# Attention, long convolution and gated feed-forward block with modulated norms

A Trainium2 kernel in Tile, and a series of changes to it. Each change is traced through the code, then its result is given.

The kernel normalises and modulates 1024 tokens of width 1024, projects them in 128-row feature blocks, runs windowed attention and a spectral long convolution, mixes both back into the residual and ends with a gated feed-forward layer. The fp32 operands of `gemm` and of the feed-forward products are split by ScalarE and VectorE into a high and a low `F32R` part, and TensorE sums three products of the parts in PSUM. The feed-forward matrices are handled in quarter blocks with precombined sums, and `ffn_down` accumulates each product over eleven trips into four banks. Tiles come from tagged pools such as `wpool`, `self.stg` and `wa` with a fixed number of slots, and a slot passes on when the last accessor of its tile is done. The framework derives semaphore waits from tile accesses; `keep_in_program_order` and `high_priority` only steer the order of issue.

## The inputs

The reference program's inputs, by name, type and shape:

~~~text
x: float32 [1, 1024, 1024]
c: float32 [1, 1024]
ctx: float32 [1, 256, 1024]
c_ctx: float32 [1024]
w_ada: float32 [1, 1024, 6144]
b_ada: float32 [1, 6144]
norm1_g: float32 [1, 1024]
norm2_g: float32 [1, 1024]
w_in: float32 [1, 1024, 5120]
na_rpb: float32 [1, 8, 15, 31]
hy_conv_w: float32 [1, 3, 1536]
hy_conv_b: float32 [1, 1536]
hy_ffn_w1: float32 [1, 33, 64]
hy_ffn_b1: float32 [1, 64]
hy_ffn_w2: float32 [1, 64, 64]
hy_ffn_b2: float32 [1, 64]
hy_sin_freq: float32 [1, 64]
hy_ffn_w3: float32 [1, 64, 2048]
hy_bias: float32 [1, 2, 512]
w_na_o: float32 [1, 512, 1024]
w_hy_o: float32 [1, 512, 1024]
w_out: float32 [1, 1024, 1024]
ffn_w1: float32 [1, 1024, 2816]
ffn_w3: float32 [1, 1024, 2816]
ffn_w2: float32 [1, 2816, 1024]
final_g: float32 [1024]
~~~

## The kernel

This version passes the check below. Parts that the changes do not touch are left out, as marked.

~~~python
import math
from contextlib import ExitStack
import numpy as np
import concourse.bass as bass
import concourse.tile as tile
from concourse import mybir
from concourse.masks import make_identity
F32 = mybir.dt.float32
F32R = mybir.dt.float32r
AF = mybir.ActivationFunctionType
ALU = mybir.AluOpType
AX = mybir.AxisListType
PSUM = bass.MemoryType.PSUM
DRAM = bass.MemoryType.DRAM
P = 128
D = 1024
T = 1024
TC = 256
NH = 22
SIDE = 477
AHEAD = 5
WAKE = 5
EPS = 1e-6
NEG = -1e30
CLASSES = ((0, 7), (4, 3), (2, 5), (6, 1))
S2 = math.sqrt(0.5)
RPB_FRONT = 144
RPB_LEN = 784
CBASE = (0, 8, 24, 32)
COFF = (15, 7, 7, -1)
TWO_PI = 2.0 * math.pi
C1 = 6.28125
C2 = TWO_PI - C1
MAGIC = 12582912.0
PI_LO = float(np.nextafter(np.float32(math.pi), np.float32(0)))
if PI_LO > math.pi:
    PI_LO = float(np.nextafter(np.float32(PI_LO), np.float32(0)))
def _constants():
# ... lines 39 to 53 left out
    L = T
# ... lines 55 to 78 left out
def _layout(i):
    A = lambda n: np.asarray(i[n])
    C = np.ascontiguousarray
# ... lines 82 to 137 left out
def _merge(*gens):
    for _ in _merged(*gens):
        pass
class Block:
    def __init__(self, tc, a, out, dump=None):
        self.tc, self.nc, self.a, self.out = tc, tc.nc, a, out
        self.ready = {}
        self.wv = []
        self.early = {}
        self.fine = self.pinned = False
        self.left = 36
        self.yrow = {}
        self.rows_done = []
        self.ya = None
    def split(self, hi, lo, src, pin=lambda i: i):
        pin(self.nc.scalar.copy(hi, src))
        pin(self.nc.vector.tensor_sub(lo, src, hi.bitcast(F32)))
    def weights(self, pool, src, n=D, tag="w", pin=False):
        nc = self.nc
        raw = pool.tile([P, D], F32, tag=tag + "r", name=tag + "r")[:, :n]
        d = nc.sync.dma_start(raw, src)
        if pin:
            self.tc.keep_in_program_order(d)
        hi = pool.tile([P, D], F32R, tag=tag + "h", name=tag + "h")[:, :n]
        lo = pool.tile([P, D], F32R, tag=tag + "l", name=tag + "l")[:, :n]
        self.split(hi, lo, raw)
        return hi, lo
    def gemm(self, ps, w, x, nk, width=512, pos=0, pin=False):
        nc = self.nc
        (wh, wl), (xh, xl) = w, x
        n = 3 * nk
        i = 0
        for k in range(nk):
            for ww, xx in ((wl, xh), (wh, xl), (wh, xh)):
                mm = nc.tensor.matmul(ps, ww[:, k * P:(k + 1) * P], xx[:, k, pos:pos + width],
                                      start=(i == 0), stop=(i == n - 1))
                if pin:
                    self.tc.keep_in_program_order(mm)
                i += 1
    def setup(self, pool):
        nc, a = self.nc, self.a
        self.ident = pool.tile([P, P], F32, name="ident")
        make_identity(nc, self.ident)
        self.eps = pool.tile([P, 1], F32, name="eps")
        nc.vector.memset(self.eps, EPS)
        cc = pool.tile([P, 8, 2], F32, name="cc")
        nc.sync.dma_start(cc, a["cc"])
        self.cs = pool.tile([P, 16], F32, name="cs")
        pin = self.tc.keep_in_program_order
        nc.scalar.activation(self.cs, cc.rearrange("p k w -> p (k w)"), AF.Silu)
        warm = pool.tile([P, 1], F32, name="warm")
        pin(nc.scalar.activation(warm, self.eps, AF.Sqrt))
        self.ng = pool.tile([P, 2, 8], F32, name="ng")
        self.bcol = pool.tile([P, 2, 8], F32, name="bcol")
        self.cw = pool.tile([P, 12, 4], F32, name="cw")
        self.times = pool.tile([P, 8, 2], F32, name="times")
        self.mod1 = pool.tile([P, 2, 2, 8], F32, name="mod1")
        self.mod2 = pool.tile([P, 2, 8], F32, name="mod2")
    def ada_rows_of(self, pool, psf, w, cs):
        nc = self.nc
        ps = psf.tile([P, 512], F32, tag="f", name="ada_ps")
# ... lines 199 to 203 left out
        b = pool.tile([P, 256], F32, tag="msb", name="msb", bufs=2)
# ... lines 205 to 213 left out
    def rstd(self, pool, ssq, n, tag):
        nc = self.nc
        std = pool.tile([P, n], F32, tag=tag + "s", name=tag + "s")
        nc.scalar.activation(std, ssq, AF.Sqrt, bias=self.eps, scale=1.0 / D)
        r = pool.tile([P, n], F32, tag=tag, name=tag)
        nc.vector.reciprocal(r, std)
        return r
    def turned(self, psf, xs, k, pin=False):
        pt = psf.tile([P, 512], F32, tag="f", name="hT_ps")
        for j, x in enumerate(xs):
            mm = self.nc.tensor.transpose(pt[:, j * P:(j + 1) * P], x[:, k * P:(k + 1) * P], self.ident)
            if pin:
                self.tc.keep_in_program_order(mm)
        return pt
    def modulated(self, pool, psf, xs, n, mod, hi, lo, raw=None):
        for k in range(8):
            self.chunk(pool, self.turned(psf, xs, k), n, mod, hi, lo, k, raw)
    def chunk(self, pool, pt, n, mod, hi, lo, k, raw=None, pin=lambda i: i, plain=False):
        nc = self.nc
        h = raw[:, k, :] if raw is not None else pool.tile([P, 512], F32, tag="htmp", name="htmp", bufs=3)
# ... lines 234 to 240 left out
    def hidden(self, pool, wpool, h1, mp, held, late, hT, hcT, psf):
        nc, a = self.nc, self.a
        xs = []
        ssq = pool.tile([P, 10], F32, name="ssq1")
        cs = pool.tile([P, 8, 32], F32, name="csp")
        nc.vector.memset(cs, 0.0)
        nc.vector.tensor_copy(cs[:, :, 0:2], self.cs.rearrange("p (k w) -> p k w", w=2))
        sel = pool.tile([P, 2], F32, name="sel")
        nc.vector.tensor_reduce(sel, self.ident.rearrange("p (j r) -> p r j", j=4)[:, 0:2, :], axis=AX.X, op=ALU.add)
        ring = lambda name: pool.tile([P, D], F32, tag="x", name=name, bufs=8)
        def load(j):
            return nc.sync.dma_start(xs[j], a["x"][j * P:(j + 1) * P, :] if j < 8 else a["ctx"][(j - 8) * P:(j - 7) * P, :])
        def square(j, pin=lambda i: i):
            junk = pool.tile([P, D], F32, tag="junk", name="junk", bufs=1)
            pin(nc.scalar.activation(junk, xs[j], AF.Square, accum_out=ssq[:, j:j + 1]))
        def scaled(j0, n, tag, pin=lambda i: i):
            std = pool.tile([P, n], F32, tag=tag + "s", name=tag + "s")
            pin(nc.scalar.activation(std, ssq[:, j0:j0 + n], AF.Sqrt, bias=self.eps, scale=1.0 / D))
            r = pool.tile([P, n], F32, tag=tag, name=tag)
            pin(nc.vector.reciprocal(r, std))
            return r
        def times(x, r, pin=lambda i: i):
            pin(nc.vector.tensor_scalar_mul(x, x, r))
# ... lines 264 to 279 left out
        def block(k):
            if k % 2 == 0:
                w = h1.tile([P, 2, 8, 256], F32, tag="hTl" if k % 4 else "hTh", name="wada")
                blocks.extend((w[:, 0], w[:, 1]))
            inorder(nc.sync.dma_start(blocks[k].rearrange("p a b -> p (a b)"), a["w_ada1"][k]))
        def weight(i):
            raw = wraws[i]
            inorder(nc.sync.dma_start(raw, a["wv"][i]))
            raws.extend((raw[:, 0:512], raw[:, 512:D]))
            wv = [(pool if i else wpool).tile([P, D], F32R, tag=t, name=t, bufs=3 if i else 2) for t in ("wh", "wl")]
            self.wv.append([t.rearrange("p (a b) -> p a b", a=2) for t in wv])
        def split_weight(k):
            self.split(*(t[:, k % 2] for t in self.wv[k // 2]), raws[k], inorder)
# ... lines 293 to 305 left out
        awake = psf.tile([P, 512], F32, tag="f", name="awake_ps")
# ... lines 307 to 313 left out
        for k in range(8):
            if k in (3, 4):
                steps(1)
            h = pool.tile([P, 512], F32, tag="htmp", name="htmp", bufs=3)
# ... lines 318 to 354 left out
        hT.append([h1.tile([P, 8, 512], F32R, tag=n, name="hT" + n[-1]) for n in ("hTh", "hTl")])
# ... lines 356 to 387 left out
    def filter_hidden(self, pool, late, psf):
        nc, a, pin = self.nc, self.a, self.tc.keep_in_program_order
        m = pool.tile([P, 2 * P + 3], F32, name="mlp")
        nc.scalar.dma_start(m, a["mlp"])
        z = pool.tile([P, T], F32, name="feat")
        nc.scalar.dma_start(z[0:66], a["feat"])
        w1, w2, col = m[0:66, 0:P], m[:, P:2 * P], m[:, 2 * P:]
        for b, w, src in ((0, w1, z[0:66]), (1, w2, z)):
            arg = pool.tile([P, T], F32, tag="farg", name="farg", bufs=1)
            kf = pool.tile([P, T], F32, tag="fkf", name="fkf", bufs=1)
            for h in range(2):
                sl = slice(h * 512, (h + 1) * 512)
                ps = psf.tile([P, 512], F32, tag="f", name="mlp_ps")
# ... lines 401 to 420 left out
    def filters(self, pool, psf, hid, w3):
# ... lines 422 to 425 left out
        def rates_of(hf):
            r = pool.tile([P, 256], F32, tag="rates", name="rates", bufs=1)
            nc.sync.dma_start(r, a["rates"][hf].broadcast_to((P, 256)))
            return r
        def step(u, at):
            hf, o = units[u]
            c0, n2, i = o * 512 + hf * 256, 2 * at, 2 * at % 4
            if i == 0:
                made[u].append(pool.tile([P, 4, 2, 256], F32, tag="v8", name="fv"))
            v = made[u][-1]
            dec, ps = [], []
            for j in range(2):
                dec.append(pool.tile([P, 512], F32, tag="dec", name="dec", bufs=2))
# ... lines 439 to 441 left out
                ps.append(psf.tile([P, 512], F32, tag="f", name="filt_ps"))
# ... lines 443 to 457 left out
        for u, (hf, o) in enumerate(units):
            v = made[u]
            b = pool.tile([1, 256], F32, tag="hb", name="hb", bufs=1)
# ... lines 461 to 463 left out
            x = pool.tile([P, 4, 2, 256], F32, tag="v8", name="fx")
# ... lines 465 to 469 left out
            for ci in range(5):
                if ci:
                    for j, us in enumerate(spectra()):
                        k = pool.tile([P, 512], F32, tag="ks", name="ks", bufs=3)
# ... lines 474 to 485 left out
    def forward(self, pool, psf, wp, wm):
        nc = self.nc
        bs = {}
        def level2(kappa, w):
            be = math.pi * (2 * kappa + 1) / 8
            t, g = math.tan(be), math.cos(be)
            x = pool.tile([P, 2, 2, 256], F32, tag="t4", name="x2")
# ... lines 493 to 495 left out
            for k, sg in ((kappa, g), (kappa + 4, -g)):
                b = pool.tile([P, 2, 2, 256], F32, tag="b", name="b", bufs=4)
# ... lines 498 to 501 left out
        def parts():
# ... lines 503 to 509 left out
            x = pool.tile([P, 2, 256], F32, tag="t2", name="x3", bufs=2)
            nc.vector.scalar_tensor_tensor(x[:, 0], b[:, 1, 1], t, b[:, 1, 0], op0=ALU.mult, op1=ALU.add)
            nc.vector.scalar_tensor_tensor(x[:, 1], b[:, 1, 0], -t, b[:, 1, 1], op0=ALU.mult, op1=ALU.add)
            m = pool.tile([P, 2, 3, P], F32, tag="mat", name="matf")
            nc.sync.dma_start(m, self.a["dft_f"][ci])
            for j in range(2):
                av = pool.tile([P, 2, 256], F32, tag="a", name="a")
                nc.vector.scalar_tensor_tensor(av, x, -g if j else g, b[:, 0], op0=ALU.mult, op1=ALU.add)
                queue.append((m[:, j], av))
        def spectra():
            for _ in range(2):
                yield self.dft(psf, *queue.pop(0))
        return parts, spectra
    def dft(self, psf, m, v):
        nc = self.nc
        ps = psf.tile([P, 512], F32, tag="f", name="dft_ps")
# ... lines 526 to 529 left out
    def conv(self, pool, psf, psc, o, hf):
        nc = self.nc
        fl = lambda t: t.rearrange("p a b c -> p (a b c)")
        u = pool.tile([P, 8, 256], F32, tag="v8", name="u")
        nc.sync.dma_start(u, self.zd[o][hf])
        wp = pool.tile([P, 4, 2, 256], F32, tag="v8", name="wp")
        wm = pool.tile([P, 4, 2, 256], F32, tag="v8", name="wm")
# ... lines 537 to 542 left out
        def product(ci, us):
            m = pool.tile([P, 2, 3, P], F32, tag="mat", name="mati")
            nc.sync.dma_start(m, self.a["dft_i"][ci])
            ys = []
            for j in range(2):
                ks = pool.tile([P, 2, 256], F32, tag="k", name="k")
                nc.sync.dma_start(ks, self.spec[o][hf][ci][j])
                uv = us[j].rearrange("p (a b) -> p a b", a=2)
                t1 = pool.tile([P, 2, 256], F32, tag="t1", name="t1", bufs=1)
                t2 = pool.tile([P, 2, 256], F32, tag="t1b", name="t2", bufs=1)
                nc.vector.tensor_tensor(t1, uv, ks[:, 0:1, :].broadcast_to((P, 2, 256)), op=ALU.mult)
                nc.vector.tensor_tensor(t2, uv, ks[:, 1:2, :].broadcast_to((P, 2, 256)), op=ALU.mult)
                y = pool.tile([P, 2, 256], F32, tag="y", name="y")
                nc.vector.tensor_sub(y[:, 0], t1[:, 0], t2[:, 1])
                nc.vector.tensor_add(y[:, 1], t1[:, 1], t2[:, 0])
                ys.append((m[:, j], y))
            return ys
        def inverse(ys):
            pb = [self.dft(psf, *y) for y in ys]
            bp = pool.tile([P, 512], F32, tag="bp", name="bp")
            nc.scalar.copy(bp, pb[1])
            return pb[0], bp
        def combine(ci, pb, bp):
            k = CLASSES[ci][0]
            e = pool.tile([P, 2, 2, 256], F32, tag="b", name="e", bufs=4)
# ... lines 568 to 570 left out
            d = pool.tile([P, 2, 256], F32, tag="t2", name="d3", bufs=2)
# ... lines 572 to 575 left out
            if ci % 2:
                kap = k - 4
                (ea, ca), (eb, cb) = es.pop(kap), es.pop(k)
                w = pool.tile([P, 4, 2, 256], F32, tag="v8", name="wk")
                d = pool.tile([P, 2, 2, 256], F32, tag="t4", name="d2")
# ... lines 581 to 608 left out
        hx = pool.tile([P, 8, 256], F32, tag="v8", name="hx")
        nc.sync.dma_start(hx, self.hxd[o][hf])
        (w0, c0), (w2, c2) = wk[0], wk[2]
        y = pool.tile([P, 8, 256], F32, tag="v8", name="yo")
# ... lines 613 to 625 left out
        for c in range(2):
            st = self.stg.tile([P, T], F32, tag="o", name="yhT")
            for h in range(2):
                ps = psf.tile([P, 512], F32, tag="f", name="yh_ps")
# ... lines 630 to 634 left out
    def tokens(self, psc, src, n, dst):
        nc = self.nc
        for h in range((n + 3) // 4):
            m = min(4, n - 4 * h)
            ps = psc.tile([P, 512], F32, tag="c", name="tm_ps")
            for j in range(m):
                nc.tensor.transpose(ps[:, j * P:(j + 1) * P], src[:, (4 * h + j) * P:(4 * h + j + 1) * P], self.ident)
            st = self.stg.tile([P, 4, P], F32, tag="tm", name="tm")
            nc.scalar.copy(st[:, :m].rearrange("p a b -> p (a b)"), ps[:, :m * P])
            nc.gpsimd.dma_start(dst[:, 4 * h:4 * h + m], st[:, :m])
    def project(self, groups, wpool, xpool, psg, psc, psf, hT, hcT, between, then):
# ... lines 646 to 649 left out
        def half(f, w, st, ps, h):
            count[0] += 1
            pt = psg[0 if self.pinned else count[0] % 2].tile([P, 512], F32, tag="g", name="in_ps")
            ps.append(pt)
            self.gemm(pt, w, hT[h], 8, 512, 0, self.pinned)
            out(f, st, ps, h)
        def out(f, st, ps, h):
# ... lines 657 to 663 left out
            elif f < 24:
                c0, c1, c2, cb = (self.cw[:, f - 12, n:n + 1] for n in range(4))
                nc.scalar.activation(st[:, sl], pt, AF.Identity, bias=cb, scale=c1)
                def tap(d0, d1, src, c):
                    nc.vector.scalar_tensor_tensor(st[:, d0:d1], src, c, st[:, d0:d1], op0=ALU.mult, op1=ALU.add)
                with self.tc.high_priority():
                    if h == 0:
                        edge = self.stg.tile([P, 1], F32, tag="edge", name="edge")
# ... lines 672 to 681 left out
        def finish(f, w, st):
            if 4 <= f < 8:
                pc = psc.tile([P, 512], F32, tag="c", name="ctx_ps")
                self.gemm(pc[:, 0:TC], w, hcT, 8, TC)
            for t in turn:
                self.tokens(psc, *t)
            turn.clear()
            if f < 8:
                nc.gpsimd.dma_start(self.qkd[f], st)
            elif f < 24:
                g, cc = (f - 12) // 4, f % 4
                turn.append((st, 8, (self.zd[0] if g == 0 else self.hxd[g - 1])[cc // 2][:, :, (cc % 2) * P:(cc % 2 + 1) * P]))
            else:
                nc.gpsimd.dma_start(self.gd[f - 24], st)
            if 4 <= f < 8:
                sc = self.stc.tile([P, TC], F32, tag="oc", name="projc")
                nc.scalar.copy(sc, pc[:, 0:TC])
                nc.gpsimd.dma_start(self.kcd[f - 4], sc)
        def opening():
            for h, n in enumerate((4, 4, 2)):
                banks = [p.tile([P, 512], F32, tag=t, name="in_ps") for p, t in
# ... lines 703 to 713 left out
                for j, pt in enumerate(banks):
                    if j % 2 == 0:
                        pair = self.stg.tile([P, T], F32, tag="o", name="vst")
# ... lines 717 to 724 left out
        for group in groups:
# ... lines 726 to 731 left out
            sts = [self.stg.tile([P, T], F32, tag="o", name="proj") for _ in group]
            pss = [[] for _ in group]
            for h in range(2):
                for f, w, st, ps in zip(group, ws, sts, pss):
                    half(f, w, st, ps, h)
                    if self.fine:
                        if h:
                            self.left -= 1
                            finish(f, w, st)
                        yield
                if group is groups[-1] and not h:
                    then()
            if not self.fine:
                for f, w, st in zip(group, ws, sts):
                    self.left -= 1
                    finish(f, w, st)
                    yield
    def attention(self, pool, kpool, prep, psums):
        nc, a = self.nc, self.a
        pin = self.tc.keep_in_program_order
        rope = [kpool.tile([P, T], F32, name=f"rope{j}") for j in range(2)]
# ... lines 753 to 756 left out
        bias = [kpool.tile([P, 640], F32, name=f"bias{i}") for i in range(nbias)]
# ... lines 758 to 761 left out
        def turned(nm, src, sl, by_window):
            x = prep.tile([P, 512], F32, tag="raw", name=nm + "raw", bufs=2)
            nc.sync.dma_start(x, src[:, sl])
            s = prep.tile([P, 512], F32, tag="shuf", name="shuf", bufs=1)
            nc.vector.stream_shuffle(s, x, swap)
            yield x
            for y, t in ((x, rope[0]), (s, rope[1])):
                t = t[:, sl]
                if by_window:
                    t = t.rearrange("p (r c i) -> p c r i", c=4, i=16)
                    y = y.rearrange("p (c r i) -> p c r i", c=4, i=16)
                nc.vector.tensor_tensor(y, y, t, op=ALU.mult)
            nc.vector.tensor_add(x, x, s)
            yield x
        def values_of(pr):
            fs = slice(pr * P, (pr + 1) * P)
            v = pool.tile([P, 16, P], F32, tag="v", name="v", bufs=2)
            for cb in range(4):
                for r in range(4):
                    nc.gpsimd.dma_start(v[32 * r:32 * r + 32].rearrange("p (a b) f -> p a b f", b=4)[:, :, cb, :],
                                        vg[:, CBASE[cb]:CBASE[cb] + 32, fs].rearrange("(a b) c f -> b c a f", b=4)[r])
            vc = pool.tile([P, 2, P], F32, tag="vc", name="vc", bufs=2)
            nc.gpsimd.dma_start(vc, self.vcd.rearrange("(n p) c -> p n c", p=P)[:, :, fs])
            tiles[pr] = {"v": v, "vc": vc, "q": [], "qr": []}
        def keys(pr):
            tl = tiles[pr]
            tl["kr"] = [prep.tile([P, T], F32R, tag=n, name=n, bufs=2) for n in ("krh", "krl")]
            x = self.stg.tile([P, 4, P], F32, tag="tm", name="kcraw")[:, 0:2].rearrange("p a b -> p (a b)")
            nc.sync.dma_start(x, self.kcd[pr])
            tl["kc"] = [prep.tile([P, TC], F32R, tag=n, name=n, bufs=2) for n in ("kch", "kcl")]
            self.split(*tl["kc"], x)
            for h in range(2):
                sl = slice(512 * h, 512 * h + 512)
                for n, x in enumerate(turned("k", self.qkd[4 + pr], sl, False)):
                    if n:
                        self.split(tl["kr"][0][:, sl], tl["kr"][1][:, sl], x)
                    yield
        def queries(pr, h):
            for nm, x in zip(("q", "qr"), turned("q", self.qkd[pr], slice(512 * h, 512 * h + 512), True)):
                q = [prep.tile([P, 512], F32R, tag=nm + n, name=nm + n, bufs=2) for n in "hl"]
                self.split(*q, x)
                tiles[pr][nm].append(q)
                yield
        def operands():
            values_of(0)
            yield from keys(0)
            yield from queries(0, 0)
            for pr in range(4):
                yield from queries(pr, 1)
                if pr < 3:
                    values_of(pr + 1)
                    yield from keys(pr + 1)
                    yield from queries(pr + 1, 0)
        grid = lambda t, b: t[b:b + 64].rearrange("p (r c) -> p r c", c=64)
        def scores(it, pr, rb, cb):
# ... lines 817 to 819 left out
            for hh in range(2):
# ... lines 821 to 827 left out
                ps = pss.tile([P, T], F32, tag="s", name="s_ps")
# ... lines 829 to 837 left out
            for ps, bt, *_ in halves:
                pe = pool.tile([P, 640], F32, tag="pe", name="pe", bufs=4)
                mx = pool.tile([P, 4], F32, tag="mx", name="mx", bufs=8)
# ... lines 841 to 847 left out
        def turn(pes, pt):
            for n, pe in enumerate(pes):
                for c in range(5):
                    at = 640 * n + c * P
                    pin(nc.tensor.transpose(pt[:, at:at + P], pe[:, c * P:(c + 1) * P], self.ident))
        def turned_out(pt):
            pts = pool.tile([P, 2, 640], F32, tag="pts", name="pts", bufs=2)
            nc.scalar.copy(pts.rearrange("p a b -> p (a b)"), pt[:, 0:1280])
            return pts
        def values(pts, pt, pr, rb, cb):
            tl = tiles[pr]
            for c in range(5):
# ... lines 860 to 864 left out
        def row(pt, pr, rb, cb):
            if (rb, cb) == (0, 0):
                self.yrow[pr] = kpool.tile([P, T], F32, tag="yrow", name="yrow", bufs=3)
# ... lines 868 to 877 left out
        for it in range(len(items) + 2):
# ... lines 879 to 881 left out
            pt = pst.tile([P, 1536], F32, tag="t", name="pt_ps")
# ... lines 883 to 892 left out
    def pairs_done(self, pr, rb, cb):
        if cb == 3:
            self.rows_done.append((pr, rb))
        if self.ya is not None:
            for pr, rb in self.rows_done:
                sl = slice(512 * rb, 512 * rb + 512)
                self.split(self.ya[0][:, pr, sl], self.ya[1][:, pr, sl], self.yrow[pr][:, sl])
            self.rows_done.clear()
    def hyena_out(self, pool, wpool, ps1):
        nc, a = self.nc, self.a
        yh = [pool.tile([P, 8, 512], F32R, tag=n, name=m).rearrange("p (c h) t -> p c (h t)", h=2)
              for n, m in (("hTh", "yhh"), ("hTl", "yhl"))]
        for c in range(4):
            for h in range(2):
                sl = slice(h * 512, (h + 1) * 512)
                raw = self.stg.tile([P, 4, P], F32, tag="tm", name="yhraw").rearrange("p a b -> p (a b)")
                nc.sync.dma_start(raw, self.yhd[c][:, sl])
                self.split(yh[0][:, c, sl], yh[1][:, c, sl], raw)
        yield
        w = self.weights(wpool, a["why"][0], 512)
        for f in range(8):
            if f == 7:
                self.first_na = self.weights(wpool, a["wna"][0], 512)
            g = self.stg.tile([P, T], F32, tag="o", name="ghy")
            nc.sync.dma_start(g, self.gd[8 + f])
            for h in range(2):
                sl = slice(h * 512, (h + 1) * 512)
                ps = ps1.tile([P, 512], F32, tag="g", name="hy_ps")
                self.gemm(ps, w, yh, 4, 512, h * 512, True)
                nc.vector.tensor_tensor(g[:, sl], ps, g[:, sl], op=ALU.mult)
                if h:
                    nc.gpsimd.dma_start(self.hyd[f], g)
                    if f < 7:
                        w = self.weights(wpool, a["why"][f + 1], 512)
                yield
# ... lines 928 to 934 left out
    def late_total(self, psf, r, ones, acc, n, h, pin=lambda i: i):
        nc = self.nc
        ps = psf.tile([P, 512], F32, tag="f", name="ar_ps")
# ... lines 938 to 943 left out
    def late_store(self, r, pair):
        for n, part in enumerate(pair):
            for j in range(4):
                self.nc.gpsimd.dma_start(self.modd[part][0:1, 256 * j:256 * j + 256],
                                         r[32 * j:32 * j + 1, 256 * n:256 * n + 256])
    def wide_sums(self, ring, pool, psf):
        nc, a, pin = self.nc, self.a, self.tc.keep_in_program_order
        pair = (3, 4)
        ones = pool.tile([P, 32], F32, name="ones")
        nc.gpsimd.memset(ones, 1.0)
        r = pool.tile([P, 512], F32, name="arow")
        self.late_rows(r, pair)
        order = [(part, k) for part in pair for k in range(8)]
        loaded = []
        def load():
            part, k = order[len(loaded)]
            loaded.append(ring("wal"))
            pin(nc.sync.dma_start(loaded[-1], a["w_ada"][k, :, part * D:(part + 1) * D]))
        def total(part, acc):
            ps = psf.tile([P, 512], F32, tag="f", name="ar_ps")
# ... lines 964 to 989 left out
        pt = psf.tile([P, 512], F32, tag="f", name="ada_t")
# ... lines 991 to 997 left out
    def ada_rows(self, pool, psf):
        nc, a, pin = self.nc, self.a, self.tc.keep_in_program_order
        pair = (2, 5)
        ones = pool.tile([P, 32], F32, name="ones", tag="ones", bufs=1)
        nc.gpsimd.memset(ones, 1.0)
        r = pool.tile([P, 512], F32, tag="arow", name="arow", bufs=1)
        self.late_rows(r, pair)
        for n, part in enumerate(pair):
            for h in range(2):
                acc = pool.tile([P, 512], F32, tag="aacc", name="aacc", bufs=2)
                for k in range(8):
                    w = pool.tile([P, 512], F32, tag="wal2", name="wal", bufs=4)
# ... lines 1010 to 1019 left out
    def run(self):
        tc, nc, a = self.tc, self.nc, self.a
        with ExitStack() as top:
            E = top.enter_context
            cpool = E(tc.tile_pool(name="const", bufs=1))
            dr = E(tc.tile_pool(name="scratch", bufs=1, space=DRAM))
            dt = lambda n, s: dr.tile(list(s), F32, name=n)
# ... lines 1027 to 1042 left out
            with ExitStack() as s1:
                E0, E1 = rows.enter_context, s1.enter_context
                h1 = E0(tc.tile_pool(name="hT1", bufs=1))
                wpool = _Bufs(E0(tc.tile_pool(name="w", bufs=2)), wr=1)
                self.stg = E0(tc.tile_pool(name="stg", bufs=2))
                h0 = E1(tc.tile_pool(name="hT0", bufs=1))
                new = lambda p, m: [p.tile([P, 8, 512], F32R, tag=n, name=m + n[-1]) for n in ("hTh", "hTl")]
                hT = [new(h0, "hT")]
                psg = [E1(tc.tile_pool(name="psg", bufs=1, space=PSUM))]
                banks = ExitStack()
                psg.append(banks.enter_context(tc.tile_pool(name="psg2", bufs=1, space=PSUM)))
                psc = banks.enter_context(tc.tile_pool(name="psc", bufs=1, space=PSUM))
                psf = banks.enter_context(tc.tile_pool(name="psf", bufs=5, space=PSUM))
                first = ExitStack()
                fpool0 = first.enter_context(tc.tile_pool(name="filt0", bufs=1, side="right"))
                held = [fpool0.tile([P, D], F32, tag=f"late{n}", name="x") for n in range(2)]
                made = []
                def late():
                    made.extend(fpool0.tile([P, D], F32, tag=f"late{n}", name=m) for n, m in enumerate(("hid", "fw3")))
                    return made
                hcT = [fpool0.tile([P, 8, TC], F32R, name=n) for n in ("hcTh", "hcTl")]
                order = [[f] for f in list(range(4, 8)) + list(range(12, 24)) + list(range(4)) + list(range(32, 40)) + list(range(24, 30))]
                order.append([30, 31])
                self.stc = first.enter_context(tc.tile_pool(name="stc", bufs=2, side="right"))
                with tc.tile_pool(name="mlp", bufs=1, side="right") as mp:
                    with tc.tile_pool(name="x0", bufs=1, side="right") as xp:
# ... lines 1069 to 1072 left out
                def side():
                    with tc.tile_pool(name="filt", bufs=3, side="right") as fp:
# ... lines 1075 to 1077 left out
                    with tc.tile_pool(name="conv", bufs=4, side="right") as cp, \
                            tc.tile_pool(name="conv8", bufs=4, side="right") as c8:
# ... lines 1080 to 1092 left out
                side_pool = lambda name, **kw: att.enter_context(tc.tile_pool(name=name, side="right", **kw))
# ... lines 1094 to 1110 left out
            with ExitStack() as s3:
                E3 = s3.enter_context
                g1 = self.stg.tile([P, D], F32, tag="o", name="g1")
                nc.gpsimd.dma_start(g1, self.modd[2].broadcast_to((P, D)))
                psf = E3(tc.tile_pool(name="psf3", bufs=8, space=PSUM))
                with ExitStack() as s5:
                    xt = lambda p, js: [p.tile([P, D], F32, name=f"x1_{j}") for j in js]
                    xp = s5.enter_context(tc.tile_pool(name="x1b", bufs=1, side="right"))
                    x1b = xt(xp, range(4, 8))
                    raw = xp.tile([P, 8, 512], F32, name="h2raw")
                    np_ = s5.enter_context(tc.tile_pool(name="n5", bufs=1, side="right"))
                    s6 = s5.enter_context(ExitStack())
                    x1 = xt(s6.enter_context(tc.tile_pool(name="x1a", bufs=1, side="right")), range(4)) + x1b
                    with tc.tile_pool(name="w4b", bufs=3, side="right") as mp:
                        with tc.tile_pool(name="w4", bufs=2, side="right") as wp:
                            last = self.mix(wp, wpool, mp, psf, g1, x1)
                        rows.close()
                        wa = _Bufs(E3(tc.tile_pool(name="wA", bufs=1)), wr=2, oh=5, ol=5, p=8, t=9)
                        hs = E3(ExitStack())
                        op = lambda p, n: [p.tile([P, 4, 512], F32R, name=f"h2_{n}{t}") for t in "hl"]
                        hp = hs.enter_context(tc.tile_pool(name="h2a", bufs=1))
# ... lines 1132 to 1145 left out
                    hp = hs.enter_context(tc.tile_pool(name="h2b", bufs=1))
                    h2.update({n: op(hp, n) for n in (3, 4, 5, 6, 7)})
                    next(early)
                    next(early)
                    for _ in self.sums(wa, psf, x1b, raw, h2):
                        next(early)
                    for _ in early:
                        pass
                with tc.tile_pool(name="wA2", bufs=2, side="right") as wb:
                    self.ffn_up(wa, wb, psf, h2)
                hs.close()
                self.ffn_down(wa, E3(tc.tile_pool(name="w7", bufs=1)), psf)
    def mix(self, wp, wo, mp, psf, g1, x1):
        nc, a = self.nc, self.a
        gs = []
        load = lambda f: self.weights(wo, a["wna"][f], 512) if f < 8 else None
        after = self.first_na
        warm = wp.tile([P, 1], F32, tag="warm", name="warm", bufs=1)
        nc.scalar.activation(warm, self.eps, AF.Sigmoid)
        for f in range(8):
            wn, after = after, load(f + 1)
            raw = wp.tile([P, D], F32, tag="wor4", name="wor", bufs=2)
            nc.sync.dma_start(raw, a["wout"][f])
            nc.vector.tensor_tensor(raw, raw, g1, op=ALU.mult)
            w = [mp.tile([P, D], F32R, tag=t, name=t) for t in ("wouh", "woul")]
            self.split(w[0], w[1], raw)
            m = [mp.tile([P, T], F32R, tag=t, name=t) for t in ("mh", "ml")]
            for h in range(2):
                sl = slice(h * 512, (h + 1) * 512)
                ps = psf.tile([P, 512], F32, tag="f", name="na_ps")
                self.gemm(ps, wn, self.ya, 4, 512, h * 512)
                ga = wp.tile([P, 2, 512], F32, tag="gate", name="gate")
# ... lines 1178 to 1182 left out
                self.split(m[0][:, sl], m[1][:, sl], ga[:, 0])
            gs.append((m, w))
            if f == 1:
                for j in range(8):
                    self.tc.keep_in_program_order(nc.sync.dma_start(x1[j], a["x"][j * P:(j + 1) * P, :]))
            if f == 7:
                return gs
            if len(gs) == 3:
                for j in range(8):
                    self.rows(psf, x1[j], gs[:2], j, "out_ps")
                gs = gs[2:]
    def rows(self, psf, x1, gs, j, name):
# ... lines 1195 to 1197 left out
        for h in range(2):
            sl = slice(h * 512, (h + 1) * 512)
            ps = psf.tile([P, 512], F32, tag="f", name=name)
# ... lines 1201 to 1206 left out
    def second_norm(self, wa, np_, xs):
        nc = self.nc
        ssq = np_.tile([P, 4], F32, tag="ssq", name="ssq2", bufs=2)
        for jj, x in enumerate(xs):
            junk = wa.tile([P, 512], F32, tag="t", name="junk2").bitcast(mybir.dt.bfloat16)
# ... lines 1212 to 1215 left out
    def sums(self, wa, psf, xs, raw, h2):
        nc = self.nc
        for k in range(4):
            b = []
            for kk in (k, k + 4):
                pt = psf.tile([P, 512], F32, tag="f", name="hT_ps")
                for j in range(4):
                    mm = nc.tensor.transpose(pt[:, j * P:(j + 1) * P], xs[j][:, kk * P:(kk + 1) * P], self.ident)
                    if j == 0:
                        self.tc.keep_in_program_order(mm)
                h = wa.tile([P, 512], F32, tag="t", name="htmp")
                nc.scalar.activation(h, pt, AF.Identity, bias=self.mod2[:, 1, kk:kk + 1],
                                     scale=self.mod2[:, 0, kk:kk + 1])
                b.append(h)
            put = lambda n, src: self.split(h2[n][0][:, k, :], h2[n][1][:, k, :], src)
            b12, b22 = b
            b11, b21 = raw[:, k, :], raw[:, k + 4, :]
            nc.vector.tensor_sub(b11, b12, b11)
            put(5, b11)
            nc.vector.tensor_sub(b12, b22, b12)
            put(7, b12)
            nc.vector.tensor_sub(b11, b22, b11)
            put(6, b11)
            put(3, b22)
            nc.vector.tensor_sub(b21, b21, b11)
            put(4, b21)
            yield
    def operand(self, ring, src):
        w = [ring.tile([P, 512], F32R, tag=t, name=t) for t in ("oh", "ol")]
        self.split(w[0], w[1], src)
        return w
    def product(self, ps, w, x, start=True, stop=True, pin=False):
        nc = self.nc
        for k in range(4):
            for i, (u, v) in enumerate(((1, 0), (0, 1), (0, 0))):
                mm = nc.tensor.matmul(ps, w[u][:, k * P:(k + 1) * P], x[v][:, k, :],
                                      start=(start and k == 0 and i == 0), stop=(stop and k == 3 and i == 2),
                                      skip_group_check=True)
                if pin and k == i == 0:
                    self.tc.keep_in_program_order(mm)
    def raw_weight(self, wa, src, bufs=None):
        raw = wa.tile([P, D], F32, tag="wr", name="wr", bufs=bufs)
        self.nc.sync.dma_start(raw, src)
        return raw
    def ffn_early(self, wa, psf, h2, pairs):
        nc, a = self.nc, self.a
        for i in range(pairs):
# ... lines 1263 to 1267 left out
            for n, w in zip(("w1", "w3"), ws):
                x = psf.tile([P, 512], F32, tag="f", name="x_ps")
                self.product(x, w[0], h2[1], True, False, True)
                self.early[i, n] = wa.tile([P, 512], F32, tag="p", name="p1")
# ... lines 1272 to 1277 left out
            t = wa.tile([P, 512], F32, tag="t", name="t")
# ... lines 1279 to 1281 left out
    def ffn_up(self, wa, wb, psf, h2):
        nc, a = self.nc, self.a
        count = [0]
        def times(ps, src, n, start=True, stop=True):
            count[0] += 1
            self.product(ps, self.operand(wb if count[0] % 4 == 0 else wa, src), h2[n], start, stop)
        def quad(i, n, act):
            p1 = self.early.get((i, n))
            new = lambda: wa.tile([P, 512], F32, tag="t", name="t")
            psum = lambda nm: psf.tile([P, 512], F32, tag="f", name=nm)
            r1, r2 = self.raw_weight(wa, a[n][i]), self.raw_weight(wb, a[n][i + NH // 2], 2)
            a11, a12, a21, a22 = (r[:, sl] for r in (r1, r2) for sl in (slice(0, 512), slice(512, D)))
            s1, s2, s3, s4 = (wb.tile([P, 512], F32, tag=t, name="ws", bufs=b)
# ... lines 1295 to 1335 left out
        for i in (first, *range(first), *range(first + 1, NH // 2)):
# ... lines 1337 to 1342 left out
            if (i, "w1") in self.early:
                g[0, 0] = wb.tile([P, 512], F32, tag="g11", name="g11", bufs=1)
# ... lines 1345 to 1350 left out
            s1, s2 = (wb.tile([P, 512], F32, tag=n, name=n, bufs=1) for n in ("g5", "g6"))
# ... lines 1352 to 1356 left out
    def ffn_down(self, wa, pool, psf):
        nc, a = self.nc, self.a
        N = NH // 2
        AHEAD, TAIL = 4, 3
        SPLIT = [(j, slice(0, 512)) for j in range(3)] + [(3, slice(0, 256)), (3, slice(256, 512))]
        fg = pool.tile([P, D], F32, name="fg")
        g2 = pool.tile([P, D], F32, name="g2b")
        w2 = [pool.tile([P, 4, 512], F32, name=f"w2_{i}") for i in range(N)]
        count = [0]
        def operand(src, early):
            count[0] += not early
            return self.operand(wa if early or count[0] % 8 < 5 else _Bufs(pool, oh=3, ol=3), src)
        def load(q, i, pin=True):
            sl = slice(512 * (q % 2), 512 * (q % 2) + 512)
            d = nc.sync.dma_start(w2[i][:, q, :], a["w2"][i + N * (q // 2)][:, sl])
            if pin:
                self.tc.keep_in_program_order(d)
        def product(n, ps, src, start, stop, loads=lambda i: ()):
            rest = []
            for i in range(N):
                early = n == 1 and i < AHEAD
                ahead = ExitStack()
                if n != 1 and i < 1 + (n == 4) or n == 4 and i >= N - TAIL:
                    ahead.enter_context(self.tc.high_priority())
                x = wa.tile([P, 512], F32, tag="t", name="ar")
                d = nc.sync.dma_start(x, self.g2d[n][i])
                if n == 1 and i >= AHEAD + 2:
                    self.tc.keep_in_program_order(d)
                if early:
                    if i % 2 == 0:
                        raw = wa.tile([P, D], F32, tag="wr", name="wr")
                    w = raw[:, 512 * (i % 2):512 * (i % 2) + 512]
                    nc.sync.dma_start(w, a["w2"][i][:, 0:512])
                else:
                    w = src(i)
                if n == 1 and i == AHEAD - 1:
                    for k in range(AHEAD, 2 * AHEAD):
                        load(0, k)
                for q, k, pin in loads(i):
                    load(q, k, pin)
                rest.append((operand(x, early), operand(w, early)))
                ahead.close()
                if n == 4 and N - TAIL <= i < N - 1:
                    continue
                for j, at in [(j, slice(0, 512)) for j in range(4)] if n != 4 or i < N - 1 else SPLIT:
                    for k, (x, w) in enumerate(rest):
                        for c, (u, v) in enumerate(((1, 0), (0, 1), (0, 0))):
                            nc.tensor.matmul(ps[j][:, at], x[u][:, j * P:(j + 1) * P], w[v][:, at],
                                             start=(start and i == 0 and c == 0),
                                             stop=(stop and i == N - 1 and k == len(rest) - 1 and c == 2),
                                             skip_group_check=True)
                    if i == N - 1:
                        yield j
                rest = []
        banks = lambda nm: [psf.tile([P, 512], F32, tag="f", name=nm) for _ in range(4)]
        held = lambda nm: [pool.tile([P, 512], F32, name=f"{nm}_{j}") for j in range(4)]
        c11, c12, c22, u3 = (held(n) for n in ("c11", "c12", "c22", "u3"))
        def t1(i):
            nc.vector.tensor_sub(w2[i][:, 0], w2[i][:, 1], w2[i][:, 0])
        def b21(i):
            if i:
                t1(i - 1)
            return w2[i][:, 2]
        def t2(i):
# ... lines 1421 to 1423 left out
            t = wa.tile([P, 512], F32, tag="p", name="t2")
# ... lines 1425 to 1427 left out
        def t3(i):
            nc.vector.tensor_sub(w2[i][:, 1], w2[i][:, 3], w2[i][:, 1])
            return w2[i][:, 1]
        def b11(i):
            if i >= 2 * AHEAD:
                load(0, i, False)
            return w2[i][:, 0]
# ... lines 1435 to 1453 left out
        for j in product(3, z, lambda i: w2[i][:, 3], False, True):
            nc.vector.tensor_add(c12[j], z[j], c12[j])
            s = self.close(wa, pool, c12[j], c12[j], j, 1, g2)
            self.finish(pool, {0: c11[j], 1: c12[j]}, (sq[j], s), j, fg)
        for n, j in enumerate(product(4, x, lambda i: w2[i][:, 2], False, True)):
            if n < 3:
                s = self.close(wa, pool, u3[j], x[j], 4 + j, 0, g2)
                self.finish(pool, {1: c22[j], 0: u3[j]}, (sq[4 + j], s), 4 + j, fg)
                continue
            at = SPLIT[n][1]
            if n == 3:
                xr = wa.tile([P, 512], F32, tag="t", name="x1f")
                nc.sync.dma_start(xr, self.x1d[4 + j][:, 0:512])
            s = self.close(wa, pool, u3[j][:, at], x[j][:, at], 4 + j, 0, g2[:, at], None, xr[:, at])
            if n == 3:
                nc.vector.tensor_add(sq[4 + j], sq[4 + j], s)
        self.finish(pool, {1: c22[j], 0: u3[j]}, (sq[4 + j], s), 4 + j, fg, nc.scalar)
    def close(self, wa, pool, c, src, j, h, g2, fg=None, x=None):
        nc = self.nc
        sl = slice(512 * h, 512 * h + 512)
        if x is None:
            x = wa.tile([P, 512], F32, tag="t", name="x1f")
            nc.sync.dma_start(x, self.x1d[j][:, sl])
            g2 = g2[:, sl]
        nc.vector.tensor_tensor(c, src, g2, op=ALU.mult)
        nc.vector.tensor_add(c, c, x)
        ssq = pool.tile([P, 1], F32, tag="ssq3", name="ssq3", bufs=8)
        junk = pool.tile([P, 512], mybir.dt.bfloat16, tag="junk", name="junk3", bufs=1)
        nc.scalar.activation(junk[:, 0:c.shape[-1]], c, AF.Square, accum_out=ssq)
        if fg is not None:
            nc.vector.tensor_tensor(c, c, fg[:, sl], op=ALU.mult)
        return ssq
    def finish(self, pool, cs, ssqs, j, fg, other=None):
        nc = self.nc
        b, r = (pool.tile([P, 1], F32, tag=t, name=t, bufs=8) for t in ("rb", "r3"))
        nc.vector.tensor_scalar(b, ssqs[0], 1.0 / D, EPS, op0=ALU.mult, op1=ALU.add)
        nc.scalar.activation(r, ssqs[1], AF.Sqrt, bias=b, scale=1.0 / D)
        nc.vector.reciprocal(r, r)
        for n, (h, c) in enumerate(cs.items()):
            sl = slice(512 * h, 512 * h + 512)
            if n:
                nc.vector.scalar_tensor_tensor(c, c, r, fg[:, sl], op0=ALU.mult, op1=ALU.mult)
            else:
                nc.scalar.activation(c, c, AF.Copy, scale=r)
            (nc.sync if n else other or nc.sync).dma_start(self.out[j * P:(j + 1) * P, sl], c)
class _Pair:
    def __init__(self, a, b):
        self.ab = a, b
    def __getitem__(self, at):
        return self.ab[at[1] // 4][:, at[1] % 4, :]
class _Bufs:
    def __init__(self, pool, others=None, **bufs):
        self.pool, self.others, self.bufs = pool, others or {}, bufs
    def tile(self, shape, dtype, tag, name, bufs=None):
        return self.others.get(tag, self.pool).tile(shape, dtype, tag=tag, name=name, bufs=self.bufs.get(tag, bufs))
def program(nc, shapes):
    args = {n: nc.dram_tensor(f"in_{n}", s, F32, kind="ExternalInput").ap() for n, s in shapes.items()}
    out = nc.dram_tensor("out_y", (T, D), F32, kind="ExternalOutput").ap()
    with tile.TileContext(nc) as tc:
        Block(tc, args, out).run()
# ... lines 1514 to 1522 left out
~~~

## The check

Each version is built for the chip and then run in the instruction-level simulator with its race detector on. The run must end, and the outputs must be finite and agree with the reference within bounds. A version can fail by a data race (a PSUM bank conflict among them), a semaphore race, a deadlock, NaN or inf, wrong values, a read of memory that it has not written, or a refusal by the build. The simulator fills memory that was never written with NaN and refuses most reads of bytes that still belong to an earlier tile. Tile gives a tile its slot at its first write; tiles of one tag take their slots in the order in which the code first writes them, while other ready work may be reordered; a deadlock over slots is found when the kernel is built.

## Change 1, to the kernel above

~~~diff
--- before.py
+++ after.py
@@ -1159,9 +1159,7 @@
         nc, a = self.nc, self.a
         gs = []
         load = lambda f: self.weights(wo, a["wna"][f], 512) if f < 8 else None
-        after = self.first_na
-        warm = wp.tile([P, 1], F32, tag="warm", name="warm", bufs=1)
-        nc.scalar.activation(warm, self.eps, AF.Sigmoid)
+        after = load(0)
         for f in range(8):
             wn, after = after, load(f + 1)
             raw = wp.tile([P, D], F32, tag="wor4", name="wor", bufs=2)
@@ -1184,7 +1182,7 @@
             gs.append((m, w))
             if f == 1:
                 for j in range(8):
-                    self.tc.keep_in_program_order(nc.sync.dma_start(x1[j], a["x"][j * P:(j + 1) * P, :]))
+                    nc.sync.dma_start(x1[j], a["x"][j * P:(j + 1) * P, :])
             if f == 7:
                 return gs
             if len(gs) == 3:
~~~

The change has `mix` load its first `wna` weights with `load(0)` rather than take `self.first_na`, and drops the `warm` Sigmoid and the program-order pin on the `x1` loads. Two things are to be checked: whether the `wpool` slots written for `self.first_na` in `hyena_out` come free for `load(0)` and `load(1)`, and whether each unpinned `x1[j]` load lands before `rows` uses it.

In `hyena_out`, `self.weights(wpool, a["wna"][0], 512)` writes one tile each of "wr", "wh" and "wl"; `wpool` has 1 slot for "wr" and 2 for each of the others. `split` reads the raw tile with `nc.scalar.copy` and `nc.vector.tensor_sub`, and the latter also reads `hi`. The other "wh"/"wl" pair holds the last `why` weights, read by the gemms of `f == 7`. None of these readers needs anything from `mix`, so both pairs come free, one for `load(0)` and one for `load(1)`. `load(2)` then takes the pair last read by the gemm of `f == 0`. `load(0)` fetches the same `a["wna"][0]`.

Each `x1[j]` is its own tile, written from the input `a["x"]` at `f == 1` and handed to `self.rows` at `f == 2`, when `len(gs) == 3`. That read after a write keeps its completion wait. The pin fixed only the issue position: the Trainium skill, page "DMA: Bandwidth & Descriptors", says that transfers on one queue can finish writing out of order and only the full semaphore count proves landing.

Verdict: it passes the check.

Result: the version passed the check.

## Change 2, to the kernel above

~~~diff
--- before.py
+++ after.py
@@ -1380,7 +1380,7 @@
                     ahead.enter_context(self.tc.high_priority())
                 x = wa.tile([P, 512], F32, tag="t", name="ar")
                 d = nc.sync.dma_start(x, self.g2d[n][i])
-                if n == 1 and i >= AHEAD + 2:
+                if n == 1 and not early:
                     self.tc.keep_in_program_order(d)
                 if early:
                     if i % 2 == 0:
@@ -1398,10 +1398,10 @@
                 ahead.close()
                 if n == 4 and N - TAIL <= i < N - 1:
                     continue
-                for j, at in [(j, slice(0, 512)) for j in range(4)] if n != 4 or i < N - 1 else SPLIT:
+                for j in range(4):
                     for k, (x, w) in enumerate(rest):
                         for c, (u, v) in enumerate(((1, 0), (0, 1), (0, 0))):
-                            nc.tensor.matmul(ps[j][:, at], x[u][:, j * P:(j + 1) * P], w[v][:, at],
+                            nc.tensor.matmul(ps[j], x[u][:, j * P:(j + 1) * P], w[v],
                                              start=(start and i == 0 and c == 0),
                                              stop=(stop and i == N - 1 and k == len(rest) - 1 and c == 2),
                                              skip_group_check=True)
@@ -1455,35 +1455,23 @@
             nc.vector.tensor_add(c12[j], z[j], c12[j])
             s = self.close(wa, pool, c12[j], c12[j], j, 1, g2)
             self.finish(pool, {0: c11[j], 1: c12[j]}, (sq[j], s), j, fg)
-        for n, j in enumerate(product(4, x, lambda i: w2[i][:, 2], False, True)):
-            if n < 3:
-                s = self.close(wa, pool, u3[j], x[j], 4 + j, 0, g2)
-                self.finish(pool, {1: c22[j], 0: u3[j]}, (sq[4 + j], s), 4 + j, fg)
-                continue
-            at = SPLIT[n][1]
-            if n == 3:
-                xr = wa.tile([P, 512], F32, tag="t", name="x1f")
-                nc.sync.dma_start(xr, self.x1d[4 + j][:, 0:512])
-            s = self.close(wa, pool, u3[j][:, at], x[j][:, at], 4 + j, 0, g2[:, at], None, xr[:, at])
-            if n == 3:
-                nc.vector.tensor_add(sq[4 + j], sq[4 + j], s)
-        self.finish(pool, {1: c22[j], 0: u3[j]}, (sq[4 + j], s), 4 + j, fg, nc.scalar)
-    def close(self, wa, pool, c, src, j, h, g2, fg=None, x=None):
+        for j in product(4, x, lambda i: w2[i][:, 2], False, True):
+            s = self.close(wa, pool, u3[j], x[j], 4 + j, 0, g2)
+            self.finish(pool, {1: c22[j], 0: u3[j]}, (sq[4 + j], s), 4 + j, fg)
+    def close(self, wa, pool, c, src, j, h, g2, fg=None):
         nc = self.nc
         sl = slice(512 * h, 512 * h + 512)
-        if x is None:
-            x = wa.tile([P, 512], F32, tag="t", name="x1f")
-            nc.sync.dma_start(x, self.x1d[j][:, sl])
-            g2 = g2[:, sl]
-        nc.vector.tensor_tensor(c, src, g2, op=ALU.mult)
+        x = wa.tile([P, 512], F32, tag="t", name="x1f")
+        nc.sync.dma_start(x, self.x1d[j][:, sl])
+        nc.vector.tensor_tensor(c, src, g2[:, sl], op=ALU.mult)
         nc.vector.tensor_add(c, c, x)
         ssq = pool.tile([P, 1], F32, tag="ssq3", name="ssq3", bufs=8)
         junk = pool.tile([P, 512], mybir.dt.bfloat16, tag="junk", name="junk3", bufs=1)
-        nc.scalar.activation(junk[:, 0:c.shape[-1]], c, AF.Square, accum_out=ssq)
+        nc.scalar.activation(junk, c, AF.Square, accum_out=ssq)
         if fg is not None:
             nc.vector.tensor_tensor(c, c, fg[:, sl], op=ALU.mult)
         return ssq
-    def finish(self, pool, cs, ssqs, j, fg, other=None):
+    def finish(self, pool, cs, ssqs, j, fg):
         nc = self.nc
         b, r = (pool.tile([P, 1], F32, tag=t, name=t, bufs=8) for t in ("rb", "r3"))
         nc.vector.tensor_scalar(b, ssqs[0], 1.0 / D, EPS, op0=ALU.mult, op1=ALU.add)
@@ -1495,7 +1483,7 @@
                 nc.vector.scalar_tensor_tensor(c, c, r, fg[:, sl], op0=ALU.mult, op1=ALU.mult)
             else:
                 nc.scalar.activation(c, c, AF.Copy, scale=r)
-            (nc.sync if n else other or nc.sync).dma_start(self.out[j * P:(j + 1) * P, sl], c)
+            nc.sync.dma_start(self.out[j * P:(j + 1) * P, sl], c)
 class _Pair:
     def __init__(self, a, b):
         self.ab = a, b
~~~

The change makes the last product in `ffn_down` close bank 3 as one 512-wide piece, simplifies `close` and `finish` to match, and pins two more `g2d` loads. Two things are to be checked: whether the pinned `ar` loads from `AHEAD` on get `wa` "t" slots without waiting on later pinned work, and whether each `ps[j]` has its complete sum before `close` reads it.

Each trip of `product` writes one "t" tile named `ar`, and `operand(x, early)` in the same trip reads it with one `nc.scalar.copy` and one `nc.vector.tensor_sub`. No `ar` tile is read in a later trip, and `wa` has nine "t" slots. The newly pinned loads are trips 4 and 5 of product 1; before them stand the pinned `load(0, k)` calls for `k` 4 to 7, which write `w2` tiles and read no `ar`. A "t" slot is released by readers written earlier; for an `ar` tile these are its splits, which wait on their loads and on "oh" and "ol" slots released by matmuls written earlier still. Slot, data and pin edges all run forward in the code, so no circle forms.

Product 4 gives bank `j` three matmuls for each of trips 0 to 7 and nine at trip 10 for the three held pairs: 33, all 512 wide. `yield j` follows the nine, so `close` reads `x[j]` after the one with `stop`. It now slices `g2[:, sl]` itself, `c` and `junk` are both 512 wide, and each of the four yields runs one `close` and one `finish`.

Verdict: it passes the check.

Result: the version passed the check.

## Change 3, on top of change 2

This one passes the check and is taken as given; later changes start from it.

~~~diff
--- before.py
+++ after.py
@@ -1376,7 +1376,7 @@
             for i in range(N):
                 early = n == 1 and i < AHEAD
                 ahead = ExitStack()
-                if n != 1 and i < 1 + (n == 4) or n == 4 and i >= N - TAIL:
+                if n != 1 and i == 0 or n == 4 and i >= N - TAIL:
                     ahead.enter_context(self.tc.high_priority())
                 x = wa.tile([P, 512], F32, tag="t", name="ar")
                 d = nc.sync.dma_start(x, self.g2d[n][i])
~~~

## Change 4, on top of change 3

~~~diff
--- before.py
+++ after.py
@@ -738,6 +738,8 @@
                         if h:
                             self.left -= 1
                             finish(f, w, st)
+                            if group is groups[-1]:
+                                then()
                         yield
                 if group is groups[-1] and not h:
                     then()
@@ -759,9 +761,20 @@
             nc.vector.memset(b[:, 0:256], 0.0)
         swap = [i ^ 16 for i in range(32)]
         tiles = {}
-        def turned(nm, src, sl, by_window):
-            x = prep.tile([P, 512], F32, tag="raw", name=nm + "raw", bufs=2)
-            nc.sync.dma_start(x, src[:, sl])
+        jobs = [(nm, pr, h) for pr in range(4) for nm, h in (("k", 0), ("k", 1), ("kc", 0), ("q", 0), ("q", 1))]
+        raws = []
+        def fetch():
+            if jobs:
+                nm, pr, h = jobs.pop(0)
+                x = prep.tile([P, 512], F32, tag="raw", name=nm + "raw", bufs=2)
+                if nm == "kc":
+                    nc.sync.dma_start(x[:, 0:TC], self.kcd[pr])
+                else:
+                    nc.sync.dma_start(x, self.qkd[pr if nm == "q" else 4 + pr][:, 512 * h:512 * h + 512])
+                raws.append(x)
+        def turned(sl, by_window):
+            x = raws.pop(0)
+            fetch()
             s = prep.tile([P, 512], F32, tag="shuf", name="shuf", bufs=1)
             nc.vector.stream_shuffle(s, x, swap)
             yield x
@@ -786,23 +799,25 @@
         def keys(pr):
             tl = tiles[pr]
             tl["kr"] = [prep.tile([P, T], F32R, tag=n, name=n, bufs=2) for n in ("krh", "krl")]
-            x = self.stg.tile([P, 4, P], F32, tag="tm", name="kcraw")[:, 0:2].rearrange("p a b -> p (a b)")
-            nc.sync.dma_start(x, self.kcd[pr])
             tl["kc"] = [prep.tile([P, TC], F32R, tag=n, name=n, bufs=2) for n in ("kch", "kcl")]
-            self.split(*tl["kc"], x)
             for h in range(2):
                 sl = slice(512 * h, 512 * h + 512)
-                for n, x in enumerate(turned("k", self.qkd[4 + pr], sl, False)):
+                for n, x in enumerate(turned(sl, False)):
                     if n:
                         self.split(tl["kr"][0][:, sl], tl["kr"][1][:, sl], x)
-                    yield
+                if h:
+                    x = raws.pop(0)
+                    fetch()
+                    self.split(*tl["kc"], x[:, 0:TC])
+                yield
         def queries(pr, h):
-            for nm, x in zip(("q", "qr"), turned("q", self.qkd[pr], slice(512 * h, 512 * h + 512), True)):
+            for nm, x in zip(("q", "qr"), turned(slice(512 * h, 512 * h + 512), True)):
                 q = [prep.tile([P, 512], F32R, tag=nm + n, name=nm + n, bufs=2) for n in "hl"]
                 self.split(*q, x)
                 tiles[pr][nm].append(q)
                 yield
         def operands():
+            fetch()
             values_of(0)
             yield from keys(0)
             yield from queries(0, 0)
@@ -894,25 +909,34 @@
         if cb == 3:
             self.rows_done.append((pr, rb))
         if self.ya is not None:
-            for pr, rb in self.rows_done:
+            for pr, rb in self.rows_done[:None if (pr, rb, cb) == (3, 1, 3) else 1]:
                 sl = slice(512 * rb, 512 * rb + 512)
                 self.split(self.ya[0][:, pr, sl], self.ya[1][:, pr, sl], self.yrow[pr][:, sl])
-            self.rows_done.clear()
+                self.rows_done.remove((pr, rb))
     def hyena_out(self, pool, wpool, ps1):
         nc, a = self.nc, self.a
         yh = [pool.tile([P, 8, 512], F32R, tag=n, name=m).rearrange("p (c h) t -> p c (h t)", h=2)
               for n, m in (("hTh", "yhh"), ("hTl", "yhl"))]
-        for c in range(4):
-            for h in range(2):
-                sl = slice(h * 512, (h + 1) * 512)
+        parts = [(c, h) for h in range(2) for c in range(4)]
+        loaded = []
+        def load(n):
+            for c, h in parts[len(loaded):len(loaded) + n]:
                 raw = self.stg.tile([P, 4, P], F32, tag="tm", name="yhraw").rearrange("p a b -> p (a b)")
-                nc.sync.dma_start(raw, self.yhd[c][:, sl])
+                nc.sync.dma_start(raw, self.yhd[c][:, h * 512:(h + 1) * 512])
+                loaded.append((c, slice(h * 512, (h + 1) * 512), raw))
+        def split(n):
+            for c, sl, raw in loaded[n:n + 2]:
                 self.split(yh[0][:, c, sl], yh[1][:, c, sl], raw)
+        load(2)
         yield
+        for n in (0, 2):
+            split(n)
+            load(2)
+            yield
+        split(4)
+        load(2)
         w = self.weights(wpool, a["why"][0], 512)
         for f in range(8):
-            if f == 7:
-                self.first_na = self.weights(wpool, a["wna"][0], 512)
             g = self.stg.tile([P, T], F32, tag="o", name="ghy")
             nc.sync.dma_start(g, self.gd[8 + f])
             for h in range(2):
@@ -1159,9 +1183,7 @@
         nc, a = self.nc, self.a
         gs = []
         load = lambda f: self.weights(wo, a["wna"][f], 512) if f < 8 else None
-        after = self.first_na
-        warm = wp.tile([P, 1], F32, tag="warm", name="warm", bufs=1)
-        nc.scalar.activation(warm, self.eps, AF.Sigmoid)
+        after = load(0)
         for f in range(8):
             wn, after = after, load(f + 1)
             raw = wp.tile([P, D], F32, tag="wor4", name="wor", bufs=2)
@@ -1184,7 +1206,7 @@
             gs.append((m, w))
             if f == 1:
                 for j in range(8):
-                    self.tc.keep_in_program_order(nc.sync.dma_start(x1[j], a["x"][j * P:(j + 1) * P, :]))
+                    nc.sync.dma_start(x1[j], a["x"][j * P:(j + 1) * P, :])
             if f == 7:
                 return gs
             if len(gs) == 3:
@@ -1358,7 +1380,6 @@
         nc, a = self.nc, self.a
         N = NH // 2
         AHEAD, TAIL = 4, 3
-        SPLIT = [(j, slice(0, 512)) for j in range(3)] + [(3, slice(0, 256)), (3, slice(256, 512))]
         fg = pool.tile([P, D], F32, name="fg")
         g2 = pool.tile([P, D], F32, name="g2b")
         w2 = [pool.tile([P, 4, 512], F32, name=f"w2_{i}") for i in range(N)]
~~~

The change prefetches attention inputs through `fetch`, drains `rows_done` gradually, staggers the `yh` loads and splits in `hyena_out`, adds `then()` calls, and loads `mix`'s first weights locally. Two things are to be checked: whether `split` writes every part of `yh` before `gemm` reads it, and whether `raws` hands each consumer its matching tile within the two "raw" slots.

`parts` lists eight pieces, `c` 0 to 3 with `h` 0, then `c` 0 to 3 with `h` 1. `load(2)` runs four times, so all eight reach a `yhraw` tile. `split(n)` covers `loaded[n:n + 2]` and runs with 0, 2 and 4, so pieces 6 and 7, which are (2, 1) and (3, 1), are never split. In `yhh`, viewed as "p (c h) t", they are blocks 5 and 7 of eight, 2 KiB each per partition.

At `f` 0 and `h` 0 the gemm reads columns 0:512, written by `split(0)` and `split(2)`. At `h` 1, `pos` is 512: `k` 0 and 1 were written by `split(4)`, but the first matmul of `k` 2 pairs `wl` with `xh` and reads `yh[0][:, 2, 512:1024]`, which nothing wrote. Tag "hTh" is also that of the earlier tiles from `new`; where `yhh` takes over such a slot, the bytes that it has not written still belong to the earlier tile, and the simulator refuses the read. A chip would multiply stale numbers and spoil tokens 512 to 1023.

`fetch` and the consumers both follow `k`, `k`, `kc`, `q`, `q` per `pr`, with one tile in use and one ahead, so the two "raw" slots suffice.

Verdict: it reads memory that it has not written, or goes out of bounds.

Result: the version read memory that it had not written, or went out of bounds.

~~~text
RuntimeError: Attempt to read data for sbuf tensor yhh_6749 (id: 1029) accessed memory that's potentially conflicting with
  - hTh_262 (line 1073, 
~~~
